# A change to a kernel

A Trainium2 kernel in raw Bass. Each change is traced through the code before it is run; then its result is given, and at the end why.

## The inputs

From the reference program:

~~~python
D_MODEL = 1024
BATCH = 1
SEQ = 512
DEPTH = 1
DEC_BATCH = 8
DEC_SEQ = 1
PAST_LEN = 4096
PAGE_SIZE = 128
N_META = 16
MLA_HEADS = 8
Q_LORA = 384
KV_LORA = 256
NOPE_DIM = 64
ROPE_DIM = 32
V_DIM = 64
ROPE_THETA = 10000.0
Q_BLOCK = 128
RET_HEADS = 4
RET_DK = 128
RET_DV = 128
RET_CHUNK = 128
D_FF = 2816
CONV_W = 3
LN_EPS = 1e-5
RMS_EPS = 1e-6
ALPHA = (2 * DEPTH) ** 0.25
BETA = (8 * DEPTH) ** -0.25
IN_SIZES = (Q_LORA, KV_LORA, ROPE_DIM, RET_HEADS * RET_DK, RET_HEADS * RET_DK, RET_HEADS * RET_DV, RET_HEADS * RET_DV, D_MODEL, D_MODEL)
N_IN = Q_LORA + KV_LORA + ROPE_DIM + 2 * RET_HEADS * RET_DK + 2 * RET_HEADS * RET_DV + 2 * D_MODEL
kernel_name = 'mla_retention_convffn_hybrid_step'
~~~

The reference program's inputs, by name, type and shape:

~~~text
x_prompt: float32 [1, 512, 1024]
x_sample: float32 [8, 1, 1024]
cache_kv_latent: float32 [1, 320, 128, 256]
cache_k_rope: float32 [1, 320, 128, 32]
state_retention: float32 [1, 8, 4, 128, 128]
state_ffn_conv: float32 [1, 8, 2, 2816]
page_table: int32 [8, 32]
meta_tokens: float32 [16, 1024]
ln0_g: float32 [1024]
ln0_b: float32 [1024]
w_in: float32 [1, 1024, 4768]
q_norm_g: float32 [1, 384]
kv_norm_g: float32 [1, 256]
w_uq: float32 [1, 384, 8, 96]
w_uk: float32 [1, 256, 8, 64]
w_uv: float32 [1, 256, 8, 64]
ret_gn_g: float32 [1, 512]
w_attn_out: float32 [1, 512, 1024]
w_ret_out: float32 [1, 512, 1024]
w_o: float32 [1, 1024, 1024]
ln1_g: float32 [1, 1024]
ln1_b: float32 [1, 1024]
w_ffn_in: float32 [1, 1024, 5632]
conv_w: float32 [1, 3, 2816]
conv_b: float32 [1, 2816]
w_ffn_out: float32 [1, 2816, 1024]
ln2_g: float32 [1, 1024]
ln2_b: float32 [1, 1024]
~~~

## The kernel

This version passes the check below. Parts that the changes do not touch are left out, as marked.

~~~python
from contextlib import ExitStack, contextmanager
import numpy as np
import concourse.bass as bass
from concourse import mybir
ALU = mybir.AluOpType
ACT = mybir.ActivationFunctionType
F32 = mybir.dt.float32
F32R = mybir.dt.float32r
I32 = mybir.dt.int32
AX = mybir.AxisListType.X
P = 128
D = 1024
KT = D // P
SEQ, META, DEC = 512, 16, 8
COLS = DEC + META + SEQ
HALF = COLS // 2
T0 = DEC + META
# ... lines 18 to 22 left out
NT = 5
# ... lines 24 to 27 left out
DFF = 2816
FT = DFF // P
PAGE, NPAGES = 128, 32
PAST = PAGE * NPAGES
NCH = 8
# ... lines 33 to 39 left out
SLOT_W = 256
# ... lines 41 to 94 left out
class Count:
    def __init__(self, sem, step=1, start=0):
        self.sem, self.step, self.n, self.term, self.inside = sem, step, start, 0, False
    def add(self, k=1):
        assert not k or not Count.looping or self.inside, f"not declared in the loop: {self.sem}"
        self.n += k
    def after(self, k=1):
        self.add(k)
        assert self.n > 0, f"a wait against zero: {self.sem}"
        return self.term + self.n * self.step
    looping = False
# ... lines 106 to 111 left out
        Count.looping = True
        yield i
        Count.looping = False
# ... lines 115 to 119 left out
def build(nc, ins, outs):
    ctx = ExitStack()
    with ctx:
        consts = {k: nc.inline_tensor(v, name=k + "_const") for k, v in shape_constants().items()}
        sems = {}
        def sem(name):
            sems[name] = ctx.enter_context(nc.semaphore(name))
            return sems[name]
# ... lines 128 to 134 left out
        XH = fixed("x_hi", [P, KT, COLS], F32R)
        XL = fixed("x_lo", [P, KT, COLS], F32R)
        RAW = fixed("w_raw", [P, 2, 8, SLOT_W])
        WH = fixed("w_hi", [P, 2, 8, SLOT_W], F32R)
        WL = fixed("w_lo", [P, 2, 8, SLOT_W], F32R)
# ... lines 140 to 146 left out
        SQ = fixed("square_consts", [P, 5, P])
        SMALL = fixed("small_consts", [P, 94])
        VT = fixed("vectors_T", [P, 9])
        CV = fixed("conv_T", [P, 88])
# ... lines 151 to 156 left out
        MV = fixed("mean_var", [P, NT, 2])
        SDV = fixed("std", [P, NT])
        RSV = fixed("rstd", [P, NT])
# ... lines 160 to 177 left out
        IDENT, ONES, MEAN, CENTRE, CAUSAL = (SQ[:, j, :] for j in range(5))
        (XK,), e0 = plan(0, ("x_tok", [P, NT, D]))
        e0 = max(e0, 32768)
        (VR, CN, LN0), _ = plan(e0 + 21760, ("vec_rows", [P, 2, P]), ("conv_rows", [16, 2, 1408]), ("ln0_T", [P, 2 * KT]))
# ... lines 182 to 189 left out
        (KS, VS, QBL, SOUT), _ = plan(
            101152, ("k_stack", [P, P], F32R), ("v_stack", [P, P], F32R), ("q_diag", [P, DEC, 32]), ("state_rows", [P, P]))
# ... lines 192 to 195 left out
        (CTOK, _, KTB, _, KRT, KRO, UQ, UK), e2 = plan(
            32768, ("c_tok", [P, NT, KVL]), ("gap0", [P, 944]), ("k_heads", [P, 2, COLS]), ("gap1", [P, 1200]),
            ("k_rope_T", [P, COLS]), ("k_rope_tok", [P, NT, ROPE]), ("w_uq", [P, 3, 2, P]), ("w_uk", [P, 2, P]))
        (QT, _, VB, UKT, SG, _), e2 = plan(
            61920, ("q_heads", [P, 2, COLS]), ("gap2", [P, 1072]), ("v_pair", [P, NT, P]), ("w_uk_T", [P, 2, 2, P]),
            ("gate_out", [P, 2, 2, LCOLS]), ("gap3", [P, 4 * DEAD]))
        assert e2 == e1
        (EX, PTS), e3 = plan(e2, ("probs", [P, 2, 528]), ("probs_T", [P, 2, NT, P]))
        (PGC,), _ = plan(0, ("pages_c", [P, 2, NPAGES, KVL]))
        (_, CTX, QAB, UV), e3b = plan(e3, ("gap5", [P, 392]), ("c_tok0", [T0, KVL]), ("q_abs", [P, 2, DEC, HEADS]), ("w_uv", [P, 2, 512]))
# ... lines 206 to 211 left out
        (QRP,), _ = plan(102752, ("q_spread", [P, DEC, 9, HEADS]))
# ... lines 213 to 224 left out
        (BH, BL, _, GWR, GWA), e5 = plan(
            0, ("ret_hi", [P, 4, LCOLS], F32R), ("ret_lo", [P, 4, LCOLS], F32R), ("gap4", [P, 8 * DEAD]), ("gated_ret", [P, 2, 2, LCOLS]),
            ("gated", [P, 2, LCOLS]))
# ... lines 228 to 232 left out
        XS = at("x_sum_T", 84000, [P, KT, COLS])
# ... lines 234 to 240 left out
        (TH, TL, HX), _ = plan(e6, ("x_sums_hi", [P, 4, 4, LHALF], F32R), ("x_sums_lo", [P, 4, 4, LHALF], F32R),
                               ("w_sum_hi5", [P, 4, P], F32R))
# ... lines 243 to 246 left out
        PS = ctx.enter_context(nc.psum_tensor("PS", [P, 8, 512], F32))
        def pair(p, lo=0, hi=P):
# ... lines 249 to 255 left out
        def head_space(hh, lo, n, rows=P):
# ... lines 257 to 263 left out
        s_fd = [sem(f"psum_full_for_dve{p}") for p in range(4)]
        s_act, s_dve, s_pool = sem("act_own_order"), sem("dve_own_order"), sem("pool_own_order")
        s_win = [sem(f"weights_landed{j}") for j in range(2)]
        s_whi, s_wsplit, s_done = sem("weights_hi"), sem("weights_split"), sem("slot_done")
        s_x = [sem(f"x_landed{t}") for t in range(NT)]
        names = ("consts_landed consts2_landed vectors_T_ready stats_ready std_ready "
                 "x_normed ln_turned x_hi_ready x_split x_tok_stored swap_ready k_feat q_feat g_ready "
# ... lines 271 to 274 left out
                 "kr_landed idx_in gate_free0 gate_free1 idx_ready rope_pages0 rope_pages1 rope_turned "
                 "page_turned q_spread half_scored q_staged parts_back "
                 "o_parts lat_turned s_full s_bank_free mx_ready mx_turned dg_ready "
                 "mx_spread exp_s sum_spread rs_ready pv_chunk pv_full olat_ready "
                 "ab_hi ab_split gates_back0 gates_back1 gates_back2 gates_back3 m_added m_hi m_split y_back "
# ... lines 280 to 293 stand in the diff
        w_in = ins["w_in"][0].rearrange("(k p) n -> p k n", p=P)
        w_ffi = ins["w_ffn_in"][0].rearrange("(k p) n -> p k n", p=P)
        w_ffo = ins["w_ffn_out"][0].rearrange("(k p) n -> p k n", p=P)
        w_ao = ins["w_attn_out"][0].rearrange("(k p) n -> p k n", p=P)
        w_ro = ins["w_ret_out"][0].rearrange("(k p) n -> p k n", p=P)
        w_o = ins["w_o"][0].rearrange("(k p) n -> p k n", p=P)
        w_uq = ins["w_uq"][0].rearrange("(k p) h n -> p k h n", p=P)
        w_uk = ins["w_uk"][0].rearrange("(k p) h n -> p k (h n)", p=P)
        w_uv = ins["w_uv"][0].rearrange("(k p) h n -> p k (h n)", p=P)
# ... lines 303 to 343 left out
        QUARTERS = quarter_homes()
# ... lines 345 to 360 left out
        def _(sp):
# ... lines 362 to 365 left out
            def slot(par, parts, first=False):
                if not first:
                    sp.wait_ge(raw_free.sem, raw_free.after())
                for dst, src in parts:
                    sp.dma_start(dst, src).then_inc(s_win[par], 16)
            def cols_slot(n, w, c0, c1, nk=8, k0=0, first=False):
                at_, ks = place(n, nk)
                slot(buf(n), [(RAW[:, at_, ks, 0:P], w[:, k0:k0 + nk, bass.ds(c0, P)]),
                              (RAW[:, at_, ks, P:2 * P], w[:, k0:k0 + nk, bass.ds(c1, P)])], first)
            sp.dma_start(XK[0:DEC, 0, :], ins["x_sample"][:, 0, :]).then_inc(s_x[0], 16)
            sp.dma_start(XK[DEC:T0, 0, :], ins["meta_tokens"]).then_inc(s_x[0], 16)
            for t in range(1, 3):
                sp.dma_start(XK[:, t, :], ins["x_prompt"][0, P * (t - 1):P * t, :]).then_inc(s_x[t], 16)
            cols_slot(0, w_in, OFF_RK, OFF_RV, first=True)
            for t in range(3, NT):
                sp.dma_start(XK[:, t, :], ins["x_prompt"][0, P * (t - 1):P * t, :]).then_inc(s_x[t], 16)
            cols_slot(1, w_in, OFF_RQ, OFF_RG, first=True)
            c2 = S["consts2_landed"]
            sp.dma_start(RR[:], consts["ret_rope"].ap()).then_inc(c2, 16)
            sp.dma_start(HC[:], consts["ret_head"].ap()).then_inc(c2, 16)
# ... lines 386 to 391 stand in the diff
            st_dram = ins["state_retention"][0].rearrange("b h k v -> k b h v")
            sto_dram = outs[8][0].rearrange("b h k v -> k b h v")
            def state_load(h):
                sp.dma_start(ST[:], st_dram[:, :, bass.ds(h, 1), :].rearrange("k b h v -> k b (h v)")
                             ).then_inc(S["state_landed"], 16)
# ... lines 397 to 406 left out
            sp.wait_ge(S["x_feat_dve"], 3)
            sp.dma_start(xT_scr, XS[:]).then_inc(S["x_tok_stored"], 16)
# ... lines 409 to 419 left out
            sp.dma_start(RAW[:, par, :, P + 96:P + 112], w_in[:, :, OFF_KR + 16:OFF_KR + 32]).then_inc(S["kr_landed"], 16)
            sp.dma_start(RAW[:, par, :, P + 112:P + 128], w_in[:, :, OFF_KR:OFF_KR + 16]).then_inc(S["kr_landed"], 16)
            sp.wait_ge(S["x_tok_stored"], 16)
            sp.dma_start(MR[64:P, :], consts["mla_rope"].ap()).then_inc(S["idx_in"], 16)
# ... lines 424 to 426 left out
            def head_weights(p):
                hw = S["head_w_landed"]
                for hh in range(2):
                    src = w_uq[:, :, bass.ds(p * 2 + hh, 1), :].rearrange("p k h n -> p k (h n)")
                    sp.dma_start(UQ[:, :, hh, 0:QD_], src[:, :, 0:QD_]).then_inc(hw, 16)
                    sp.dma_start(UQ[:, :, hh, QD_:QD_ + 16], src[:, :, QD_ - 16:QD_]).then_inc(hw, 16)
                    sp.dma_start(UQ[:, :, hh, QD_ + 16:P], src[:, :, NOPE:NOPE + 16]).then_inc(hw, 16)
                sp.dma_start(UK[:], w_uk[:, :, bass.ds(p * P, P)]).then_inc(hw, 16)
            head_weights(0)
            def store(dst, src):
                sp.dma_start(dst, src).then_inc(S["out_stored"], 16)
# ... lines 438 to 478 left out
            for j, name in enumerate(("ln1_g", "ln1_b")):
                sp.dma_start(GB1[:, j, :], ins[name][0].partition_broadcast(P)).then_inc(S["gb_landed"], 16)
# ... lines 481 to 485 left out
            for part, nf in enumerate(FFN_TILES):
# ... lines 487 to 496 left out
                else:
                    for j, (jj, s) in enumerate(Y_SLOTS):
                        cols_slot(no + j, w_ffo, jj * 2 * P, jj * 2 * P + P, hk, f0 + hk * s)
                        if j == 3:
                            sp.wait_ge(S["y_first"], 1)
                            for g, name in enumerate(("ln2_g", "ln2_b")):
                                sp.dma_start(GB2[:, g, :], ins[name][0].partition_broadcast(P)
                                             ).then_inc(S["gb_landed"], 16)
                f0 += nf
            cst = Count(S["cst_ready"])
            sp.wait_ge(cst.sem, cst.after(3))
            for j in range(2):
                store(outs[5][0, 0, j].rearrange("(f p) -> f p", p=P), CST[j:2 * FT:2, 0, :])
# ... lines 510 to 516 stand in the diff
                sp.wait_ge(y_out.sem, y_out.after())
                store(outs[0][0, P * (t - 1):P * t, :], YK[:, t, :])
            sp.wait_ge(out_stored.sem, out_stored.after(2 + DEC + NT))
# ... lines 520 to 527 stand in the diff
                nc.gpsimd.indirect_dma_start(
                    out=page_pair(b, c).rearrange("p r c -> p (r c)"), out_offset=None,
                    in_=pair_rows, in_offset=bass.IndirectOffsetOnAxis(ap=IDX2[:, b, c // 2:c // 2 + 1], axis=0)
                ).then_inc(page_sem(b, c), 16)
            def rope_page(b):
                nc.gpsimd.indirect_dma_start(
                    out=PGR[:, b % 2, :, :].rearrange("p r c -> p (r c)"), out_offset=None, in_=rope_rows,
                    in_offset=bass.IndirectOffsetOnAxis(ap=IDX[:, b, NCH:NCH + 1], axis=0)
# ... lines 536 to 538 left out
            for c in range(0, NCH, 2):
# ... lines 540 to 546 left out
            for b in range(1, DEC):
                for c in range(0, NCH, 2):
                    if b >= 3:
                        pool.wait_ge(S["pv_chunk"], (b - 3) * NCH + c + 2)
                    pool.sem_inc(S["go_on"])
                    turned = (b - 1) * NCH + c
                    if turned > 0:
                        pool.wait_ge(S["page_turned"], turned)
# ... lines 555 to 560 left out
        def _(act):
            chain = Count(S["act_own_order"])
            landed = [Count(s_win[j], 16) for j in range(2)]
            reuse = Count(s_done)
            done = Count(s_done)
            fa = [Count(s_fa[p]) for p in range(4)]
            def hi(n, nk=8, first=False):
                par = buf(n)
                act.wait_ge(landed[par].sem, landed[par].after(2))
                if not first:
# ... lines 571 to 588 stand in the diff
                act.wait_ge(stats.sem, stats.after())
                nc.scalar.activation(SDV[0:r, t:t + 1], MV[0:r, t, 1:2], ACT.Sqrt, bias=EPS[0:r, 0:1]
                                     ).then_inc(S["std_ready"], 1)
            def feat(t0, t1):
                cols = slice(tile_cols(t0)[0], sum(tile_cols(t1)))
                for k in range(4):
                    last = nc.scalar.activation(XS[:, k, cols], PS[:, 4 + k // 2, 256 * (k % 2):256 * (k % 2) + 256],
                                                ACT.Identity, scale=LN0[:, k:k + 1], bias=LN0[:, KT + k:KT + k + 1])
                last.then_inc(S["x_feat"], 1)
            def feat_hi(k0, cols):
# ... lines 599 to 605 stand in the diff
            act.wait_ge(S["x_feat_dve"], 1)
            act.wait_ge(S["x_feat"], 1)
            feat_hi(0, COL_A)
            act.wait_ge(S["x_feat_dve"], 2)
            feat_hi(4, COL_A)
            hi(1, first=True)
            deviation_of(3, tile_cols)
            deviation_of(4, tile_cols)
            act.wait_ge(turned.sem, turned.after(2))
            feat(3, 4)
            act.wait_ge(S["x_feat"], 2)
            feat_hi(0, COL_B)
            act.wait_ge(S["x_feat_dve"], 3)
            feat_hi(4, COL_B)
            k_feat, q_feat, head_done = Count(S["k_feat"]), Count(S["q_feat"]), Count(S["head_done"])
            def swap(scale):
                for lo in (0, 64):
                    ins_ = nc.scalar.activation(two(SW[lo:lo + 64, :]), pair(0, 64 - lo, 128 - lo), ACT.Copy,
# ... lines 624 to 739 left out
            def hi_quarter(n, q):
                par, k = buf(n), slice(2 * q, 2 * q + 2)
                if q == 0:
                    act.wait_ge(landed[par].sem, landed[par].after(2))
                    act.wait_ge(reuse.sem, reuse.after())
                last = nc.scalar.activation(WH[:, par, k], RAW[:, par, k], ACT.Copy)
                if q == 3:
                    last.then_inc(s_whi, 1)
# ... lines 748 to 814 left out
            def ret_hi():
                act.wait_ge(S["pv_chunk"], (DEC - 2) * NCH + 5)
# ... lines 817 to 854 left out
            def row_hi(t):
                act.wait_ge(turned.sem, turned.after())
# ... lines 857 to 903 left out
            for part, nf in enumerate(FFN_TILES):
# ... lines 905 to 924 left out
                def x_sums_hi():
                    act.wait_ge(S["sums_ready"], 4)
                    for j in range(4):
                        last = nc.scalar.activation(TH[:, j], TF[:, j], ACT.Copy)
                    last.then_inc(S["sums_hi"], 1)
                def save(j, bank, products):
                    act.wait_ge(product.sem, product.after(products))
                    nc.scalar.activation(SV[:, j], PS[:, bank, 0:LHALF], ACT.Copy).then_inc(S["sum_saved"], 1)
                def next_quarters(n):
                    par = buf(n)
                    a11, a12, _, a22 = raw_quarters(par)
                    act.wait_ge(landed[par].sem, landed[par].after(2))
                    act.wait_ge(reuse.sem, reuse.after())
                    for j, src, sums in ((0, a11, 0), (1, None, 1), (3, a22, 0), (2, None, 2), (4, None, 0), (5, a12, 0),
# ... lines 939 to 941 left out
                        nc.scalar.activation(QUARTERS[part][j][0][:], QUARTERS[part][j][2][:] if src is None else src, ACT.Copy
                                             ).then_inc(S["sums_hi"], 1)
# ... lines 944 to 1005 left out
        def _(dve):
            chain = Count(S["dve_own_order"])
            whi = Count(s_whi)
# ... lines 1009 to 1011 left out
            def lo(n, nk=8):
                at_, ks = place(n, nk)
                dve.wait_ge(whi.sem, whi.after())
                V.tensor_tensor(WL[:, at_, ks], RAW[:, at_, ks], WH[:, at_, ks].bitcast(F32), ALU.subtract
                                ).then_inc(s_wsplit, 1)
            def lo_quarter(n, q):
                par, k = buf(n), slice(2 * q, 2 * q + 2)
                if q == 0:
                    dve.wait_ge(whi.sem, whi.after())
                last = V.tensor_tensor(WL[:, par, k], RAW[:, par, k], WH[:, par, k].bitcast(F32), ALU.subtract)
                if q == 3:
                    last.then_inc(s_wsplit, 1)
            std, x_hi = Count(S["std_ready"]), Count(S["x_hi_ready"])
# ... lines 1025 to 1027 left out
            def x_stats(t):
                r = tile_cols(t)[1]
                dve.wait_ge(s_x[t], 16 if t else 32)
                for j in range(2):
                    V.bn_stats(STAT[0:r, t, j, :], XK[0:r, t, 512 * j:512 * j + 512]).then_inc(chain.sem, 1)
                    chain.add()
                dve.wait_ge(chain.sem, chain.after(0))
                V.bn_aggr(MV[0:r, t, :], STAT[0:r, t, :, :].rearrange("p a b -> p (a b)")).then_inc(S["stats_ready"], 1)
                stats.add()
            def x_norm(t):
                r = tile_cols(t)[1]
                dve.wait_ge(std.sem, std.after())
                V.reciprocal(RSV[0:r, t:t + 1], SDV[0:r, t:t + 1]).then_inc(chain.sem, 1)
                dve.wait_ge(chain.sem, chain.after())
                V.tensor_scalar(XK[0:r, t, :], XK[0:r, t, :], MV[0:r, t, 0:1], RSV[0:r, t:t + 1], ALU.subtract, ALU.mult
                                ).then_inc(S["x_normed"], 1)
            def feat(ks, t0, t1):
# ... lines 1045 to 1090 stand in the diff
                V.scalar_tensor_tensor(two(dst), pair(0), scale, two(RR[:, 0, :]), ALU.mult, ALU.mult).then_inc(chain.sem, 1)
                dve.wait_ge(chain.sem, chain.after())
                V.tensor_tensor(dst, dst, TP[:], ALU.add).then_inc(s_out, 1)
            def head_const(h, c0, n):
                return HC[:, bass.ds(h, 1), c0:c0 + n].rearrange("p a c -> p (a c)")
            C_KD, C_KD0, C_G1, C_GP = (2 * P + T0 + j for j in range(4))
            def outputs_back(h):
                dve.wait_ge(fd[3].sem, fd[3].after())
                V.tensor_copy(OT[:, DEC:T0], PS[:, 7, DEC:T0])
                V.tensor_copy(OT[:, T0:], PS[:, 6, :])
                dve.wait_ge(fd[2].sem, fd[2].after())
                dve.wait_ge(state_landed.sem, state_landed.after())
                V.scalar_tensor_tensor(ST[:].rearrange("p (a b) v -> p a (b v)", a=2),
                                       ST[:].rearrange("p (a b) v -> p a (b v)", a=2), head_const(h, C_G1, 1),
                                       PS[:, 4:6, :], ALU.mult, ALU.add).then_inc(S["sn_ready"], 1)
# ... lines 1106 to 1108 left out
            def inverse_deviation():
                dve.wait_ge(sd_ready.sem, sd_ready.after())
                V.reciprocal(ORS[:], ORS[:]).then_inc(chain.sem, 1)
            def readout(h):
                dve.wait_ge(g_ready.sem, g_ready.after())
                dve.wait_ge(chain.sem, chain.after())
                V.tensor_tensor(OC[:], OC[:], ORS[:], ALU.mult).then_inc(chain.sem, 1)
# ... lines 1116 to 1120 left out
            def ret_head(h, prev):
# ... lines 1122 to 1152 left out
                V.tensor_tensor(VS[32:64, :], VTOK[32:64, 0, :], VS[32:64, :].bitcast(F32), ALU.subtract).then_inc(chain.sem, 1)
# ... lines 1154 to 1182 left out
            V.tensor_scalar(IDX[:, :, NCH], PTI[:], 4.0, SMALL[:, 24:25], ALU.mult, ALU.add).then_inc(S["idx_ready"], 1)
# ... lines 1184 to 1193 left out
            def rotated(p, j):
                dve.wait_ge(chain.sem, chain.after(0))
                V.tensor_tensor(two(TQ[R0, 0, :]), pair(p, 96, 128), two(MR[R1, :]), ALU.mult)
                V.tensor_tensor(two(TQ[R0, 1, :]), pair(p, 64, 96), two(MR[R0, :]), ALU.mult).then_inc(chain.sem, 1)
# ... lines 1198 to 1208 left out
            V.reciprocal(RIN[:], RIN[:]).then_inc(chain.sem, 1)
# ... lines 1210 to 1214 left out
            V.reciprocal(QSQ[:, 2, :], QSQ[:, 2, :]).then_inc(chain.sem, 1)
# ... lines 1216 to 1223 left out
            def tokens_back():
# ... lines 1225 to 1232 left out
                V.tensor_copy(KRO[0:T0, 0, :], PS[0:T0, 7, P:P + ROPE]).then_inc(S["tok_out_ready"], 1)
# ... lines 1234 to 1256 left out
            def normalise(s):
# ... lines 1258 to 1261 left out
                V.reciprocal(SMX[0:r, at_ + 7:at_ + 8], SMX[0:r, at_ + 4:at_ + 5]).then_inc(chain.sem, 1)
# ... lines 1263 to 1265 left out
            def attn_pair(p, final=False):
# ... lines 1267 to 1304 left out
                V.tensor_copy(at_p[:, T0:], PS[:, 2, :]).then_inc(S["attn_done"], 1)
# ... lines 1306 to 1334 left out
            def inv_sum(par):
                dve.wait_ge(sums.sem, sums.after())
                V.reciprocal(SSM[:, par, 32:40], PS[:, 7, P + 8:P + 16]).then_inc(S["rs_ready"], 1)
# ... lines 1338 to 1343 left out
            def sample_dve(b):
# ... lines 1345 to 1355 left out
                else:
                    dve.wait_ge(S["ab_hi"], 1)
                    V.tensor_tensor(BL[:], BT[:, :, DEAD:], BH[:].bitcast(F32), ALU.subtract).then_inc(S["ab_split"], 1)
# ... lines 1359 to 1454 left out
            def row_norm(t, banks=(1, 3), gb_=GB1, rows=0):
# ... lines 1456 to 1462 left out
                dve.wait_ge(std.sem, std.after())
                V.reciprocal(RSV[0:r, t:t + 1], SDV[0:r, t:t + 1]).then_inc(chain.sem, 1)
                dve.wait_ge(chain.sem, chain.after())
                dve.wait_ge(S["row_taken"], rows + t + 1)
                V.scalar_tensor_tensor(y, y, RSV[0:r, t:t + 1], gb_[0:r, 1, :], ALU.mult, ALU.add).then_inc(S["x_normed"], 1)
# ... lines 1468 to 1517 left out
            first, gelu, h_hi = Count(S["conv_first"]), Count(S["gelu_done"]), Count(S["h_hi"])
            product, saved = Count(S["sum_product"]), Count(S["sum_saved"])
            quarter_hi, w_sum = Count(S["sums_hi"], start=1), Count(S["sums_ready"], start=4)
            def conv(m, f):
                dve.wait_ge(first.sem, first.after())
                V.scalar_tensor_tensor(ACC[:, m, DEC:], AB[:, m, 1:1 + LMETA + SEQ],
                                       CV[:, bass.ds(f + FT, 1)], ACC[:, m, DEC:], ALU.mult, ALU.add).then_inc(chain.sem, 1)
                chain.add()
                V.scalar_tensor_tensor(
                    ACC[:, m, 0:DEC], PV[:, bass.ds(f, 1), 1:2 * DEC:2].rearrange("p a c -> p (a c)"),
                    CV[:, bass.ds(f + FT, 1)], ACC[:, m, 0:DEC], ALU.mult, ALU.add).then_inc(chain.sem, 1)
# ... lines 1529 to 1531 left out
                V.scalar_tensor_tensor(
                    ACC[:, m, 0:DEC].rearrange("p (k r) -> p k r", k=2), css(f), CV[:, bass.ds(f + 2 * FT, 1)],
                    ACC[:, m, 0:DEC].rearrange("p (k r) -> p k r", k=2), ALU.mult, ALU.add).then_inc(S["conv_acc"], 1)
            for part, nf in enumerate(FFN_TILES):
# ... lines 1536 to 1545 left out
                def ffn_in_pair(i, next_a, next_b, between=None):
# ... lines 1547 to 1551 left out
                    for m in range(2):
# ... lines 1553 to 1557 left out
                        V.tensor_tensor(two(GL[:, m]), two(GL[:, m]), live_pair(2 + m), ALU.mult).then_inc(S["h_ready"], 1)
# ... lines 1559 to 1562 left out
                def x_sums():
# ... lines 1564 to 1567 left out
                    V.tensor_tensor(TF[:, 0], b12, b11, ALU.subtract).then_inc(ready, 1)
                    V.tensor_tensor(TF[:, 2], b22, b12, ALU.subtract).then_inc(ready, 1)
                    dve.wait_ge(ready, 1)
                    V.tensor_tensor(TF[:, 1], b22, TF[:, 0], ALU.subtract).then_inc(ready, 1)
                    dve.wait_ge(ready, 3)
                    V.tensor_tensor(TF[:, 3], b21, TF[:, 1], ALU.subtract).then_inc(ready, 1)
                def x_sums_lo():
                    dve.wait_ge(S["sums_hi"], 1)
                    V.tensor_tensor(TL[:], TF[:], TH[:].bitcast(F32), ALU.subtract).then_inc(S["sums_split"], 1)
                def next_quarters(n):
                    a11, a12, a21, a22 = raw_quarters(buf(n))
                    q = QUARTERS[part]
                    def quarter_lo(j, src, his, done_sem):
# ... lines 1581 to 1584 left out
                    split, ready = S["sums_split"], S["sums_ready"]
                    quarter_lo(0, a11, 1, split)
                    V.tensor_tensor(q[1][2][:], a11, a21, ALU.subtract).then_inc(ready, 1)
                    V.tensor_tensor(q[4][2][:], a21, a22, ALU.add).then_inc(ready, 1)
                    dve.wait_ge(ready, w_sum.after(2))
                    V.tensor_tensor(q[2][2][:], q[4][2][:], a11, ALU.subtract).then_inc(ready, 1)
                    quarter_lo(1, None, 1, split)
                    dve.wait_ge(ready, w_sum.after())
                    V.tensor_tensor(q[6][2][:], a12, q[2][2][:], ALU.subtract).then_inc(ready, 1)
# ... lines 1594 to 1599 left out
                def ffn_in_sums(i, next_a, next_b, last=False):
# ... lines 1601 to 1620 left out
                    V.tensor_tensor(GL[:, 0, LHALF:], GL[:, 0, LHALF:], PS[:, BANK_A, 0:LHALF], ALU.mult).then_inc(S["h_ready"], 1)
# ... lines 1622 to 1661 left out
            def conv_rows():
                dve.wait_ge(fd[3].sem, fd[3].after())
                V.tensor_copy(CST[0:2 * FT, 0, :], PS[0:2 * FT, 6, 0:P]).then_inc(S["cst_ready"], 1)
                for k in range(2):
                    V.tensor_copy(CST[0:4 * FT, 1 + k, :], PS[0:4 * FT, 7, k * P:(k + 1) * P]).then_inc(S["cst_ready"], 1)
# ... lines 1667 to 1694 left out
            for t in range(3, NT):
# ... lines 1696 to 1698 left out
                V.bn_aggr(MV[:, t, :], STAT[:, t, :, :].rearrange("p a b -> p (a b)")).then_inc(S["stats_ready"], 1)
# ... lines 1700 to 1702 left out
        def _(pe):
            T = nc.tensor
            free = [Count(s_free[p]) for p in range(4)]
            split = Count(s_wsplit)
            def tile(par, m, nk, xh, xl, k0, p, done=None, start=True, stop=True, halves=(0, 1), ks=None, n=HALF, kw=0):
                for k in ks or range(nk):
                    for w, xs in ((WH, (xh, xl)), (WL, (xh,))):
                        for j, x in enumerate(xs):
                            for half in halves:
                                bank = 2 * p + half
                                last = T.matmul(PS[:, bank, 0:n], w[:, par, kw + k, m * P:(m + 1) * P],
                                                x[:, k0 + k, half * n:(half + 1) * n],
                                                start=start and k == 0 and w is WH and j == 0,
                                                stop=stop and k == nk - 1 and w is WL)
                if done is not None:
                    last.then_inc(done, 1)
            def small(p, lhs, rhs, done):
                for half in range(2):
                    for i, (a, b) in enumerate(zip(lhs, rhs)):
                        last = T.matmul(PS[:, 2 * p + half, 0:HALF], a, b[:, half * HALF:(half + 1) * HALF],
# ... lines 1723 to 1729 stand in the diff
                    last = T.transpose(out if t else PS[:, 2, T0 * k:T0 * (k + 1)], XK[0:r, t, k * P:(k + 1) * P],
                                       IDENT[0:r, 0:r])
                last.then_inc(S["ln_turned"], 1)
            pe.sem_inc(s_free[0], 1)
            pe.sem_inc(s_free[1], 1)
            pe.sem_inc(s_free[2], 1)
# ... lines 1736 to 1746 stand in the diff
                        T.matmul(PS[:, 0, 0:HALF], w[:, 0, k, 0:P], x[:, k, 0:HALF], start=k == 0 and w is WH and x is XH,
                                 stop=k == 7 and x is XL)
                pe.wait_ge(S["vectors_T_ready"], 1)
                for k0 in (0, 4):
                    ks = range(k0, k0 + 4)
                    pe.wait_ge(S["x_hi_ready"], 1 + k0 // 4)
                    terms(WH, XH, ks)
                    if k0 == 0:
                        pe.wait_ge(split.sem, split.after())
                    terms(WL, XH, ks)
                    pe.wait_ge(x_split.sem, x_split.after())
# ... lines 1758 to 1772 stand in the diff
                tile(0, 0, 8, XH, XL, 0, 0, s_fa[0], halves=(1,), ks=range(4, 8))
                pe.wait_ge(S["conv_taken"], 1)
                tile(0, 1, 8, XH, XL, 0, 1, s_done, halves=(1,))
            k_feat, q_feat, g_ready = Count(S["k_feat"]), Count(S["q_feat"]), Count(S["g_ready"])
            inner, sn, ot = Count(S["inner_ready"]), Count(S["sn_ready"]), Count(S["ot_ready"])
            sq, sd, tok = Count(S["sq_ready"]), Count(S["sd_ready"]), Count(S["tok_ready"])
            def outputs():
# ... lines 1780 to 1784 left out
                T.matmul(PS[:, 7, 0:T0], VTOK[0:T0, 0, :], IN0[0:T0, :], start=True, stop=True).then_inc(s_fd[3], 1)
# ... lines 1786 to 1788 left out
                last.then_inc(s_fd[2], 1)
            def sample_out():
                pe.wait_ge(sn.sem, sn.after())
                for b in range(DEC):
                    rows_ = slice(32 * (b % 4), 32 * (b % 4) + 32)
                    last = T.matmul(PS[rows_, 6, 0:P], QBL[:, b, :], ST[:, b, :], start=b < 4, stop=b >= 4,
                                    skip_group_check=True)
                last.then_inc(S["sample_rows"], 1)
            rows_back = Count(S["rows_back"])
            def sample_sum():
                pe.wait_ge(rows_back.sem, rows_back.after())
                T.matmul(PS[:, 7, 32:32 + DEC], SOUT[:], SMALL[:, 58:58 + DEC], start=True, stop=True).then_inc(s_fd[3], 1)
# ... lines 1801 to 1816 left out
            def ret_head(prev):
                if prev:
                    ready = split.after()
                    pe.wait_ge(s_whi, ready)
                    by_weights(lambda: pe.wait_ge(split.sem, ready))
# ... lines 1822 to 1831 left out
                pe.wait_ge(split.sem, split.after())
# ... lines 1833 to 1843 left out
                for t in range(1, NT):
                    c, _ = evac_cols(t)
                    T.transpose(PS[:, 4, P * (t - 1):P * t], RK[:, c], IDENT)
                    last = T.transpose(PS[:, 5, P * (t - 1):P * t], RV[:, c], IDENT)
                last.then_inc(s_fd[2], 1)
# ... lines 1849 to 1852 left out
                for j, x in enumerate((RK, RV)):
                    for g in range(3):
                        last = T.matmul(PS[32 * g:32 * g + 32, 6, P * j:P * (j + 1)], x[:, 0:32], IDENT, start=True, stop=True,
                                        skip_group_check=True)
                last.then_inc(s_fd[3], 1)
# ... lines 1858 to 1860 left out
                for t in range(1, NT):
                    c, _ = evac_cols(t)
                    T.matmul(PS[:, 4, P * (t - 1):P * t], RK[:, c], RQ[:, c], start=True, stop=True)
                    last = T.matmul(PS[:, 5, P * (t - 1):P * t], KDEC[:, t, :], VTOK[:, t, :], start=True, stop=True)
                last.then_inc(s_fd[2], 1)
                T.matmul(PS[0:T0, 6, 0:T0], RK[:, 0:T0], RQ[:, 0:T0], start=True, stop=True)
                T.matmul(PS[:, 6, P:2 * P], KDEC[0:T0, 0, :], VTOK[0:T0, 0, :], start=True, stop=True
                         ).then_inc(s_fd[3], 1)
# ... lines 1869 to 1873 left out
            pe.wait_ge(split.sem, split.after())
# ... lines 1875 to 1880 left out
            pe.wait_ge(split.sem, split.after())
# ... lines 1882 to 1891 left out
            pe.wait_ge(split.sem, split.after())
# ... lines 1893 to 1905 left out
            def gate(g, k_range=range(8), full=False):
                half = g % 2
                if 0 in k_range:
                    if g % 4 == 0:
                        pe.wait_ge(split.sem, split.after())
# ... lines 1911 to 1941 left out
            def weigh(t):
                r = tile_cols(t)[1]
                for k in range(t + 1):
                    w = P if k else META
                    for hh in range(2):
                        rows_ = slice(64 * hh, 64 * hh + 64)
                        out = PS[rows_, 2, P * (t - 1):P * t] if t else PS[rows_, 3, 0:T0]
                        last = T.matmul(out, VB[0:w, k, rows_], PTS[0:w, hh, k, 0:r], start=k == 0, stop=k == t,
                                        skip_group_check=True)
# ... lines 1951 to 1975 left out
            def turn_tokens():
                for t in range(1, NT):
                    c, _ = evac_cols(t)
# ... lines 1979 to 1981 left out
                last.then_inc(s_fd[2], 1)
                for j in range(2):
                    T.transpose(PS[0:T0, 6, j * P:(j + 1) * P], CNT[:, j, 0:T0], IDENT)
                for t in range(1, NT):
                    c, _ = evac_cols(t)
                    T.transpose(PS[:, 7, ROPE * (t - 1):ROPE * t], KRT[0:ROPE, c], IDENT[0:ROPE, 0:ROPE])
                T.transpose(PS[0:T0, 7, P:P + ROPE], KRT[0:ROPE, 0:T0], IDENT[0:ROPE, 0:ROPE]).then_inc(s_fd[3], 1)
            def attn_pair(p, first=False):
# ... lines 1990 to 2002 left out
                last.then_inc(s_fd[2], 1)
# ... lines 2004 to 2016 left out
                last.then_inc(s_fd[3], 1)
# ... lines 2018 to 2033 left out
                last.then_inc(s_fd[1], 1)
# ... lines 2035 to 2080 left out
            def score_new(b):
                out = PS[0:DEC, 6, 256:264]
                for ct in range(2):
                    T.matmul(out, CN8[:, ct, :], QAB[:, ct, b, :], start=ct == 0, stop=False,
                             skip_group_check=True)
# ... lines 2086 to 2294 left out
            for part, nf in enumerate(FFN_TILES):
# ... lines 2296 to 2303 left out
                def sum_product(j, xh, xl, bank, start, saves):
# ... lines 2305 to 2310 left out
                    hi_, lo_, _ = QUARTERS[part][j]
# ... lines 2312 to 2412 left out
def kernel(**inputs):
# ... lines 2414 to 2418 left out
    arrays, ins, outs = {}, {}, []
    for name in _INS:
        a = _np.ascontiguousarray(inputs[name])
        arrays[f"in_{name}_dram"] = a
        ins[name] = nc.dram_tensor(f"in_{name}_dram", a.shape, _mybir.dt.from_np(a.dtype), kind="ExternalInput").ap()
    for i, shape in enumerate(_OUTS):
        outs.append(nc.dram_tensor(f"out_{i}_dram", shape, _mybir.dt.float32, kind="ExternalOutput").ap())
# ... lines 2426 to 2428 left out
~~~

## The check

Each version is built for the chip and then run in the instruction-level simulator with its race detector on. The run must end, and the outputs must be finite and agree with the reference within bounds. A version can fail by a data race, a semaphore race, a deadlock, NaN or inf, wrong values, a read of memory that it has not written, or a refusal by the build. The simulator fills memory that was never written with NaN and refuses most reads of bytes that still belong to an earlier tile. The race detector takes semaphore waits and drains, with what follows from them, as order. Queue order serves between TensorE's matmuls and transposes, except in the row-tile case below; on another engine it does not order a compute instruction's write after an earlier compute instruction's read, whatever the distance. It also counts as data races, when nothing orders them, two engines on one PSUM bank and 32-partition quadrant, reads included; two matmuls from different row tiles of one tiling mode into one bank and quadrant; and two Pool instructions in which different Q7 cores both read or both write the same 16 partitions, the cores being counted from each operand's start partition. A wait on an engine's compute instruction covers its earlier compute instructions. Most reads of SBUF or PSUM bytes last written under another tensor's name are refused, padding included.

## Change 1, to the kernel above

~~~diff
--- before.py
+++ after.py
@@ -280,14 +280,15 @@
                  "ln0_ready x_feat x_feat_dve conv_turned conv_taken sample_rows rows_back merge_full merge_taken o_full o_taken row_full row_taken y_first y_full y_taken "
                  "gb_landed conv_first conv_acc gelu_done h_ready "
                  "h_hi cst_ready go_on rows_set "
-                 "sum_product sum_saved sums_ready sums_hi sums_split").split()
+                 "sum_product sum_saved sums_ready sums_hi sums_split "
+                 "unit_landed conv_w_landed conv_w_turned x0_scaled x0_normed").split()
         for n in names:
             sem(n)
-        s_pg = [[sem(f"pages_landed{j}_{c}") for c in range(2, NCH)] for j in range(2)]
-        s_pf = [[sem(f"first_pages_landed{j}_{c}") for c in range(2)] for j in range(3)]
+        s_pg = [[sem(f"pages_landed{j}_{c}") for c in range(2, NCH, 2)] for j in range(2)]
+        s_pf = [sem(f"first_pages_landed{j}") for j in range(3)]
         def page_sem(b, c):
             c -= c % 2
-            return s_pf[b % 3][c] if c < 2 else s_pg[b % 2][c - 2]
+            return s_pf[b % 3] if c < 2 else s_pg[b % 2][c // 2 - 1]
         def page_count(b, c):
             return b // 3 + 1 if c < 2 else b // 2 + 1
         S = sems
@@ -386,6 +387,7 @@
             sp.dma_start(SMALL[:], consts["small"].ap()).then_inc(c2, 16)
             sp.dma_start(CN[:].rearrange("p a b -> p (a b)"),
                          ins["state_ffn_conv"][0].rearrange("b j f -> (b j) f")).then_inc(c2, 16)
+            sp.dma_start(SQ[:, 1:5, :], consts["square"].ap()[:, 1:5, :]).then_inc(c2, 16)
             for q in range(4):
                 sp.dma_start(PTI[q:P:4, :], ins["page_table"].rearrange("b j -> j b"),
                              allow_slow_non_contiguous=True).then_inc(c2, 16)
@@ -510,7 +512,7 @@
             for b in range(DEC):
                 k, r = divmod(b, 4)
                 store(outs[9][0, b, 1].rearrange("(f p) -> f p", p=P), CST[r:4 * FT:4, 1 + k, :])
-            y_out = Count(S["x_normed"], start=2 * NT)
+            y_out = Count(S["x_normed"], start=2 * NT - 1)
             sp.wait_ge(y_out.sem, y_out.after())
             store(outs[1][:, 0, :], YK[0:DEC, 0, :])
             for t in range(1, NT):
@@ -520,8 +522,17 @@
             assert out_stored.n == 7 + 2 + DEC + NT
         @block.gpsimd
         def _(pool):
-            chain = Count(S["pool_own_order"])
-            turned = Count(S["ln_turned"])
+            for j in range(3):
+                pool.dma_start(VR[j * FT:(j + 1) * FT, 1, :],
+                               ins["conv_w"][0, j].rearrange("(k p) -> k p", p=P)).then_inc(S["conv_w_landed"], 16)
+            pool.dma_start(VR[3 * FT:4 * FT, 1, :],
+                           ins["conv_b"][0].rearrange("(k p) -> k p", p=P)).then_inc(S["conv_w_landed"], 16)
+            pool.wait_ge(S["x0_scaled"], 1)
+            nc.gpsimd.tensor_scalar(XK[0:T0, 0, :], XK[0:T0, 0, :], MV[0:T0, 0, 0:1], RSV[0:T0, 0:1], ALU.subtract, ALU.mult
+                                    ).then_inc(S["x0_normed"], 1)
+            for n in range(2):
+                pool.wait_ge(s_whi, n + 1)
+                nc.gpsimd.tensor_tensor(WL[:, n], RAW[:, n], WH[:, n].bitcast(F32), ALU.subtract).then_inc(s_wsplit, 1)
             pair_rows = ins["cache_kv_latent"][0].rearrange("n (q r) c -> (n q) (r c)", q=16)
             rope_rows = ins["cache_k_rope"][0].rearrange("n (q r) c -> (n q) (r c)", q=4)
             def chunk_pair(b, c):
@@ -571,18 +582,13 @@
                     act.wait_ge(reuse.sem, reuse.after())
                 at_, ks = place(n, nk)
                 nc.scalar.activation(WH[:, at_, ks], RAW[:, at_, ks], ACT.Copy).then_inc(s_whi, 1)
-            act.dma_start(SQ[:], consts["square"].ap()).then_inc(S["consts_landed"], 16)
+            act.dma_start(IDENT, consts["square"].ap()[:, 0, :]).then_inc(S["unit_landed"], 16)
             row = 0
             for name, k in (("q_norm_g", 3), ("kv_norm_g", 2), ("ret_gn_g", 4), ("ln0_g", 8), ("ln0_b", 8)):
                 rows_in = ins[name] if k == 8 else ins[name][0]
                 act.dma_start(VR[row:row + k, 0, :], rows_in.rearrange("(k p) -> k p", p=P)
                               ).then_inc(S["consts_landed"], 16)
                 row += k
-            for j in range(3):
-                act.dma_start(VR[j * FT:(j + 1) * FT, 1, :],
-                              ins["conv_w"][0, j].rearrange("(k p) -> k p", p=P)).then_inc(S["consts_landed"], 16)
-            act.dma_start(VR[3 * FT:4 * FT, 1, :],
-                          ins["conv_b"][0].rearrange("(k p) -> k p", p=P)).then_inc(S["consts_landed"], 16)
             stats, turned = Count(S["stats_ready"]), Count(S["ln_turned"])
             def deviation_of(t, tile=live_tile):
                 r = tile(t)[1]
@@ -599,7 +605,7 @@
                 nc.scalar.activation(XH[:, k0:k0 + 4, cols], XS[:, k0:k0 + 4, cols], ACT.Copy).then_inc(S["x_hi_ready"], 1)
             for t in range(3):
                 deviation_of(t, tile_cols)
-            hi(0, first=True)
+            landed[0].add(2)
             act.wait_ge(S["ln0_ready"], 1)
             act.wait_ge(turned.sem, turned.after(3))
             feat(1, 2)
@@ -1045,46 +1051,57 @@
                 cols = slice(tile_cols(t0)[0], sum(tile_cols(t1)))
                 dve.wait_ge(S["ln_turned"], t1 + 1)
                 for k in ks:
-                    src = PS[:, 4 + k // 2, 256 * (k % 2):256 * (k % 2) + 256] if t0 else PS[:, 2, T0 * k:T0 * (k + 1)]
+                    src = PS[:, 4 + k // 2, 256 * (k % 2):256 * (k % 2) + 256]
                     last = V.tensor_scalar(XS[:, k, cols], src, LN0[:, k:k + 1], LN0[:, KT + k:KT + k + 1], ALU.mult, ALU.add)
                 last.then_inc(S["x_feat_dve"], 1)
+            def feat_first():
+                x0 = XS[:, :, 0:T0]
+                dve.wait_ge(S["ln_turned"], 2)
+                V.tensor_tensor(x0, PS[:, 2, 0:KT * T0].rearrange("p (k c) -> p k c", k=KT),
+                                LN0[:, 0:KT].unsqueeze(2).to_broadcast([P, KT, T0]), ALU.mult).then_inc(chain.sem, 1)
+                dve.wait_ge(chain.sem, chain.after())
+                V.tensor_tensor(x0, x0, LN0[:, KT:2 * KT].unsqueeze(2).to_broadcast([P, KT, T0]), ALU.add
+                                ).then_inc(S["x_feat_dve"], 1)
             def feat_lo(k0, cols):
                 dve.wait_ge(x_hi.sem, x_hi.after())
                 V.tensor_tensor(XL[:, k0:k0 + 4, cols], XS[:, k0:k0 + 4, cols], XH[:, k0:k0 + 4, cols].bitcast(F32),
                                 ALU.subtract).then_inc(S["x_split"], 1)
             x_stats(0)
             x_stats(1)
-            x_norm(0)
+            dve.wait_ge(std.sem, std.after())
+            V.reciprocal(RSV[0:T0, 0:1], SDV[0:T0, 0:1]).then_inc(S["x0_scaled"], 1)
             x_norm(1)
             x_stats(2)
             dve.wait_ge(fd[0].sem, fd[0].after())
             V.tensor_copy(LN0[:], PS[:, 0, 9:9 + 2 * KT]).then_inc(S["ln0_ready"], 1)
+            V.tensor_copy(VT[:], PS[:, 0, 0:9]).then_inc(S["vectors_T_ready"], 1)
             x_norm(2)
-            V.tensor_copy(CV[:], PS[:, 1, 0:4 * FT])
-            V.tensor_copy(VT[:], PS[:, 0, 0:9]).then_inc(S["vectors_T_ready"], 1)
+            dve.wait_ge(s_win[0], 32)
+            V.tensor_copy(WH[:, 0], RAW[:, 0]).then_inc(s_whi, 1)
             dve.wait_ge(S["ln0_ready"], 1)
-            feat(range(KT), 0, 0)
+            feat_first()
             feat(range(4, KT), 1, 2)
-            lo(0)
             feat_lo(0, COL_A)
             feat_lo(4, COL_A)
             x_stats(3)
             x_stats(4)
             x_norm(3)
             x_norm(4)
+            dve.wait_ge(S["conv_w_turned"], 1)
+            V.tensor_copy(CV[:], PS[:, 1, 0:4 * FT]).then_inc(S["vectors_T_ready"], 1)
             feat(range(4, KT), 3, 4)
             feat_lo(0, COL_B)
             feat_lo(4, COL_B)
             vt = Count(S["vectors_T_ready"])
-            dve.wait_ge(vt.sem, vt.after())
+            dve.wait_ge(vt.sem, vt.after(2))
             dve.wait_ge(S["conv_turned"], 1)
             V.tensor_copy(PV[:].rearrange("p f c -> p (f c)"), PS[:, 3, 0:2 * DEC * FT]).then_inc(S["conv_taken"], 1)
-            lo(1)
+            whi.add(2)
             swap_ready, q_feat = Count(S["swap_ready"]), Count(S["q_feat"])
             state_landed, sd_ready, g_ready = Count(S["state_landed"], 16), Count(S["sd_ready"]), Count(S["g_ready"])
             final_stored = Count(S["final_state_stored"], 16)
             c2 = Count(S["consts2_landed"], 16)
-            dve.wait_ge(c2.sem, c2.after(8))
+            dve.wait_ge(c2.sem, c2.after(9))
             def rotate(dst, scale, s_out):
                 dve.wait_ge(swap_ready.sem, swap_ready.after())
                 V.tensor_tensor(TP[:], SW[:], RR[:, 1, :], ALU.mult)
@@ -1723,7 +1740,10 @@
                                         start=i == 0, stop=i == len(lhs) - 1)
                 last.then_inc(done, 1)
             def x_forward(t):
-                pe.wait_ge(normed.sem, normed.after())
+                if t:
+                    pe.wait_ge(normed.sem, normed.after())
+                else:
+                    pe.wait_ge(S["x0_normed"], 1)
                 r = tile_cols(t)[1]
                 for k in range(KT):
                     out = PS[:, 4 + k // 2, 256 * (k % 2) + P * ((t - 1) % 2):256 * (k % 2) + P * ((t - 1) % 2) + P]
@@ -1736,11 +1756,19 @@
             pe.sem_inc(s_free[3], 1)
             x_split, normed = Count(S["x_split"]), Count(S["x_normed"])
             c1, c2 = Count(S["consts_landed"], 16), Count(S["consts2_landed"], 16)
-            pe.wait_ge(c1.sem, c1.after(10))
-            T.transpose(PS[:, 0, 0:9 + 2 * KT], VR[0:9 + 2 * KT, 0, :], IDENT[0:9 + 2 * KT, 0:9 + 2 * KT])
-            T.transpose(PS[:, 1, 0:4 * FT], VR[0:4 * FT, 1, :], IDENT[0:4 * FT, 0:4 * FT]).then_inc(s_fd[0], 1)
-            for t in range(3):
+            def keep_warm(n):
+                for _ in range(n):
+                    T.matmul(PS[:, 3, 3 * P:4 * P], IDENT, IDENT, start=True, stop=True, skip_group_check=True)
+            pe.wait_ge(S["unit_landed"], 16)
+            keep_warm(8)
+            pe.wait_ge(c1.sem, c1.after(5))
+            T.transpose(PS[:, 0, 0:9 + 2 * KT], VR[0:9 + 2 * KT, 0, :], IDENT[0:9 + 2 * KT, 0:9 + 2 * KT]).then_inc(s_fd[0], 1)
+            keep_warm(4)
+            for t in (1, 0, 2):
                 x_forward(t)
+            pe.wait_ge(S["conv_w_landed"], 16 * 4)
+            T.transpose(PS[:, 1, 0:4 * FT], VR[0:4 * FT, 1, :], IDENT[0:4 * FT, 0:4 * FT]).then_inc(S["conv_w_turned"], 1)
+            keep_warm(8)
             def first_slot():
                 def terms(w, x, ks):
                     for k in ks:
@@ -1758,15 +1786,16 @@
                     terms(WH, XL, ks)
                 pe.wait_ge(S["x_feat"], 1)
                 pe.wait_ge(S["x_feat_dve"], 2)
+                tile(0, 1, 8, XH, XL, 0, 1, halves=(0,))
                 x_forward(3)
-                tile(0, 1, 8, XH, XL, 0, 1, halves=(0,), ks=range(4))
                 x_forward(4)
-                tile(0, 1, 8, XH, XL, 0, 1, halves=(0,), ks=range(4, 8))
-                pe.wait_ge(c2.sem, c2.after(8))
+                pe.wait_ge(c2.sem, c2.after(9))
                 rows = CN[:].rearrange("p a b -> p (a b)")
                 for f in range(FT):
                     last = T.transpose(PS[:, 3, 16 * f:16 * f + 16], rows[:, f * P:(f + 1) * P], IDENT[0:16, 0:16])
                 last.then_inc(S["conv_turned"], 1)
+                keep_warm(4)
+                pe.wait_ge(S["vectors_T_ready"], 2)
                 pe.wait_ge(x_split.sem, x_split.after())
                 tile(0, 0, 8, XH, XL, 0, 0, halves=(1,), ks=range(4))
                 pe.wait_ge(x_split.sem, x_split.after())
~~~

### Trace

1. Hunks in order.
- Names: five new semaphores; `s_pg` and `s_pf` shrink, `page_sem` re-indexed.
- SP: `SQ[:, 1:5]` loaded on `consts2_landed`; `y_out` starts at `2 * NT - 1`.
- Pool: conv-row DMAs into `VR[:, 1]`, the norm of `XK` tile 0, `WL` for slots 0 and 1.
- ACT: only `IDENT` loaded, on `unit_landed`; conv DMAs removed; `hi(0, first=True)` becomes `landed[0].add(2)`.
- DVE: `feat_first`; `x_norm(0)` cut to its reciprocal; `WH[:, 0]` copy; `CV` copy moved; `lo(0)`, `lo(1)` removed; `vt.after(2)`, `c2.after(9)`.
- PE: `x_forward(0)` waits on `x0_normed`; `keep_warm` into bank 3; order (1, 0, 2); bank-1 transpose moved; `first_slot` reordered, with a wait `vectors_T_ready >= 2`.

2. Page semaphores. `c` is rounded to even, so c = 2, 4, 6 give indices 0, 1, 2 of a list of three. Semaphores fall from 12 + 6 to 6 + 3; with five added the total drops by four.

3. Counts. `consts_landed` has five DMAs left, and PE waits `after(5)` = 80. `consts2_landed`: RR, HC, SMALL, CN, SQ and four PTI loads make 9, so 144 on DVE and PE. `conv_w_landed`: 4 × 16 = 64, as waited. `x_normed` loses one increment. SP's start goes from 10 to 9, and PE's `normed` takes four steps (tiles 1, 2, 3, 4) against four increments. Any ACT use of `x_normed`, of `consts2_landed` or of `SQ[:, 1:5]` lies in lines left out.

4. `ln_turned` under order (1, 0, 2). Value 2 means tiles 1 and 0 are turned; `feat_first` waits 2 and reads bank 2, written by `x_forward(0)`. The `feat` calls for tiles 1–2 wait 3, those for 3–4 wait 5. All hold. In `feat_first` the product and the sum are separated by `dve.wait_ge(chain.sem, chain.after())`, with one increment per count. One input is in PSUM, 8 × 24 = 192 columns; the two SBUF inputs of the add both start at partition 0.

5. Pool's norm of tile 0. It waits `x0_scaled`, raised by the DVE reciprocal, which covers the earlier `bn_stats` reads of `XK` and the `bn_aggr` write of `MV`. All operands are SBUF and start at partition 0. PE reads `XK` tile 0 after `x0_normed`. Ordered both ways.

6. `s_whi` now has two producers. Can ACT's `hi(1, first=True)` meet Pool's wait for 1? It is issued after `act.wait_ge(S["x_feat_dve"], 2)`, and those increments come from DVE instructions after the `WH[:, 0]` copy, so they cover it. Value 1 is slot 0, value 2 is slot 1. The copy waits `s_win[0] >= 32`; `landed[0].add(2)` and `whi.add(2)` keep later counts aligned. Pool raises `s_wsplit` twice, replacing the two `lo` increments, slot 1 only after `s_whi >= 2`. Pool's `WL` instructions read `RAW` and `WH` from partition 0, so each core keeps its own 16 partitions. The definition of `raw_free` is left out. Whether Pool may write a float32r output, the Trainium skill does not say, so a refusal cannot be excluded.

7. Bank 0. The `VT` copy now follows the `LN0` copy directly and raises `vectors_T_ready` to 1. The printed diff context of `first_slot` places `terms` writing `PS[:, 0, 0:HALF]` after `pe.wait_ge(S["vectors_T_ready"], 1)`, which covers both reads.

8. Bank 3. `keep_warm` writes columns 384–511 on all partitions. The first three calls have no other printed user of that bank. The fourth sits here:
`last.then_inc(S["conv_turned"], 1)`, then `keep_warm(4)`, then `pe.wait_ge(S["vectors_T_ready"], 2)`.
DVE does `dve.wait_ge(S["conv_turned"], 1)` and copies `PS[:, 3, 0:352]` into `PV`. Columns are disjoint, but bank and quadrants are shared. The Trainium skill, "PSUM — Partial Sum Buffer", states that disjoint columns of one bank and quadrant still collide.

9. Is `keep_warm(4)` before the copy? `conv_turned` is attached to the last transpose, earlier than the four matmuls, so it does not cover them. Other DVE waits ahead of the copy: `conv_w_turned` and `ln_turned >= 5` come from earlier PE instructions. `feat_lo(·, COL_B)` waits `x_hi_ready` 3 and 4 from ACT, whose waits lead back to `ln_turned` 5 and `x_feat_dve` 3, again earlier on PE. `vt.after(2)` is DVE's own increment. None follows a `keep_warm(4)` matmul.

10. Is it after the copy? The only wait for `conv_taken` is `pe.wait_ge(S["conv_taken"], 1)`, placed after both `tile(0, 0, ...)` calls and so later than `keep_warm(4)`. PE's last wait before the warm-up is `c2.after(9)`, a DMA count. The four matmuls carry no increment. A TensorE write and a DVE read of bank 3, all four quadrants, are unordered in both directions.

11. Bank mapping of the reordered tiles. `tile(0, 1, ..., 1, halves=(0,))` writes bank 2·1 + 0 = 2, after `x_feat_dve >= 2`, which covers `feat_first`'s read of bank 2. `x_forward(3)` overwrites banks 4–7 after `x_feat >= 1` and `x_feat_dve >= 2`, covering both readers. The inputs `XH`, `XL` of `tile(0, 1, ..., 1, halves=(0,))` for `COL_A` were waited inside the `k0` loop.

12. Bank 1. Transposed after `conv_w_landed >= 64`, read by the `CV` copy after `conv_w_turned`, overwritten by `tile(0, 0, ..., halves=(1,))` after `vectors_T_ready >= 2`. The `CV` copy is the second increment of that semaphore and is on the same engine as the first. Bank 0 has no DVE reader at that point, and bank 1 is idle on PE until the wait passes.

13. Cycles. PE's wait on `vectors_T_ready >= 2` needs the `CV` copy, which needs `conv_w_turned` (early on PE) and `x_norm(4)`. That needs `std_ready` from `deviation_of(4)`, after `hi(1)` and `x_feat_dve >= 2`, none of which needs late PE work. `split >= 1` needs Pool, which needs `x0_scaled` and `s_whi >= 1`, both early on DVE. No cycle appears in the printed lines.

14. Weighing. The counts agree with their producers, and banks 0, 1, 2 and 4–7 each have a closing wait. The pair in steps 8–10 has no ordering on any schedule, and the check counts two engines on one bank and quadrant as a data race; it occurs within the first weight slot, before any output is stored. A build refusal of the float32r write on Pool is only possible, and ranks below it. The expected first failure is a PSUM bank conflict between `keep_warm(4)` and the `PV` copy on bank 3.

Verdict before the run: it fails with a data race (chance of passing: 7 in 100).

### Result

The version failed with a data race.

~~~text
PsumBankConflict: PSUM bank conflict (core 0): DVE READ(PS) and the earlier PE WRITE(PS) both use PSUM bank 3, partitions 0-31, and nothing orders them: the earlier instruction is PE instruction #136 and engine DVE is only synchronized with PE instructions through #132.
Prior Instruction I-4422 :  PE Matmult out=[dt.float32@PS_set+1920:[[4096, 128], [1, 128]]] in=[dt.float32@square_consts_59_set:[[640, 128], [1, 128]], dt.float32@square_consts_59_set:[[640, 128], [1, 128]]] start_tensor_calc=True stop_tensor_calc=True tile_size=(128, 128) tile_position=(0, 0) 
Current Instruction I-2224 : DVE TensorCopy wait:S[conv_turned]>=1 out=[dt.float32@conv_prev_T_63_set:[[352, 128], [1, 352]]] in=[dt.float32@PS_set+1536:[[4096, 128], [1, 352]]]  update:S[conv_taken]++1
~~~

## Trying a fix

Steps 8 to 10 found this fault. DVE's `PV` copy, from offset 1536, is synchronized through PE #132; the earlier write, PE #136, starts at 1920 = 1536 + 384, in bank 3. It fits the last matmul of `keep_warm(4)`, which must precede the transpose carrying `conv_turned`.

~~~diff
--- before.py
+++ after.py
@@ -1790,4 +1790,5 @@
                 x_forward(3)
                 x_forward(4)
+                keep_warm(4)
                 pe.wait_ge(c2.sem, c2.after(9))
                 rows = CN[:].rearrange("p a b -> p (a b)")
@@ -1795,5 +1796,4 @@
                     last = T.transpose(PS[:, 3, 16 * f:16 * f + 16], rows[:, f * P:(f + 1) * P], IDENT[0:16, 0:16])
                 last.then_inc(S["conv_turned"], 1)
-                keep_warm(4)
                 pe.wait_ge(S["vectors_T_ready"], 2)
                 pe.wait_ge(x_split.sem, x_split.after())
~~~

All `keep_warm` matmuls now precede the last conv transpose, so the wait for `conv_turned` covers every one. The earlier three calls were already covered. The transposes use columns 0 to 351 and follow in PE queue order, and no count changes. The remaining risk is a fault hidden behind the first: `s_wsplit` now has Pool and DVE as producers, and the DVE increment for slot 2 is likely, but not visibly, after Pool's second. Chance of passing: 80 in 100.

The patched version passed the check.

The run confirms that the order supplied is enough for the check; the patched version was not run on a chip. The patch cures the fault: the warm-up matmuls now come under the existing `conv_turned` wait, with no new wait or count. It gives up the warm-up between the last conv transpose and `pe.wait_ge(S["vectors_T_ready"], 2)`. The forecast's "likely" for the slot 2 increment guessed at left-out lines; the run reported nothing there.

## Why change 1 failed

The rule that decides the case is that two engines on one PSUM bank and quadrant collide even at disjoint columns. It comes from the check and from the Trainium skill, "PSUM — Partial Sum Buffer". Before the change, the transposes were the last printed bank-3 writes ahead of the copy, and `conv_turned` covered them. A chip would be harmed too whenever the two overlap: that page reports error 1004 and mostly wrong data for the colliding reader (not run).

The trace in hindsight. Steps 8 to 10 decided it, and what they say of `keep_warm(4)` and the `PV` copy holds. The wait and the matmul that step 7 places in the diff context stand in the kernel listing, and the order it draws from them holds. Step 3 left ACT's uses of `x_normed`, `consts2_landed` and `SQ[:, 1:5]` to left-out lines, and step 6 did the same for `raw_free`. Step 8's aside that the first three warm-up calls have no other printed user of bank 3 is too wide if taken literally. The conv transposes and the `PV` copy use that bank too, but they come later, and `conv_turned` orders the copy after those calls. Users in left-out lines stayed open. The patched version differs from the failing one only in the place of `keep_warm(4)` and passed, so these doubts are settled for the check. So is step 6's doubt about Pool's float32r output: the build accepted it in the failing and in the patched version. Its behaviour on a chip is not run.

To carry over. When dummy matmuls are added to keep TensorE warm, check which PSUM bank they write and whether every read or write of the same bank and quadrant by another engine is ordered before or after them. A signal attached to an earlier TensorE instruction does not cover them, and disjoint columns give no protection.
